# Hybrid transformer stack: windowed, latent and sparse attention, recurrent unit, MLPs

A Trainium2 kernel in Tile, and a series of changes to it. Each change is traced through the code, then its result is given.

The kernel keeps the residual stream as eight `[P, T]` blocks `x[c]` and runs through pooling, attention, LRU and MLP stages, each ending in a `residual` add out of PSUM. Matrix products run on the tensor engine into the eight slots of tag `ps`, with activations split into `hi` and `lo` parts. Evacuation and elementwise work go to the vector, scalar and GpSimd engines. The code is written as Python generators that `fl` interleaves at build time: `go` starts a task, and `wait` or `waitc` holds one until another is done. Tile adds the semaphores and hands out the slots, among them the `NB = 69` blocks of tag `b` and the single-slot tags of `cons`.

## The inputs

The reference program's inputs, by name, type and shape:

~~~text
x: float32 [1, 512, 1024]
e_norm_mix: float32 [1, 1024]
e_w_in: float32 [1, 1024, 1280]
e_sink: float32 [1, 8]
e_w_pool: float32 [1, 4, 128, 128]
e_pool_scale: float32 [1, 512]
e_w_out: float32 [1, 1024, 1024]
o_norm_mix: float32 [1, 1024]
o_w_in: float32 [1, 1024, 1440]
o_g_cq: float32 [1, 256]
o_w_uq: float32 [1, 256, 768]
o_g_ckv: float32 [1, 128]
o_w_ukv: float32 [1, 128, 1024]
o_conv_w: float32 [1, 4, 512]
o_conv_b: float32 [1, 512]
o_lru_wa: float32 [1, 2, 8, 64, 64]
o_lru_ba: float32 [1, 2, 512]
o_lru_wx: float32 [1, 2, 8, 64, 64]
o_lru_bx: float32 [1, 2, 512]
o_lru_lambda: float32 [1, 2, 512]
o_w_out: float32 [1, 1024, 1024]
norm_mlp: float32 [2, 1024]
w_mlp1: float32 [2, 1024, 4096]
w_mlp2: float32 [2, 4096, 1024]
final_norm: float32 [1024]
p_2: float32 [1, 1, 512, 256]
norm_mix_2: float32 [1, 1024]
w_in_2: float32 [1, 1024, 4114]
conv_w_2: float32 [1, 3, 256]
conv_b_2: float32 [1, 256]
cmp_pe_2: float32 [1, 2, 32, 64]
cmp_w1_2: float32 [1, 2, 2048, 64]
cmp_w2_2: float32 [1, 2, 64, 64]
w_out_2: float32 [1, 1024, 1024]
w_ple_gate_2: float32 [1, 1024, 1024]
w_ple_proj_2: float32 [1, 256, 1024]
norm_final_2: float32 [1024]
~~~

## The kernel

This version passes the check below. Parts that the changes do not touch are left out, as marked.

~~~python
import math
from contextlib import ExitStack
import numpy as np
import concourse.bass as bass
import concourse.tile as tile
from concourse import mybir
from concourse._compat import with_exitstack
F32 = mybir.dt.float32
F32R = mybir.dt.float32r
BF16 = mybir.dt.bfloat16
AF = mybir.ActivationFunctionType
ALU = mybir.AluOpType
AX = mybir.AxisListType
PSUM = bass.MemoryType.PSUM
P = 128
T = 512
D = 1024
NC = D // P
NQ = T // P
EPS = 1e-6
NEG = -1.0e30
_PRM = (
# ... lines 23 to 27 left out
_PO = {}
# ... lines 29 to 32 left out
NPRM = _n
_CST = (
# ... lines 35 to 38 left out
NKEEP = 324
_CO = {}
# ... lines 41 to 44 left out
NCST = _n
_WT = {}
_WN = []
def _wadd(name, cols):
    _WT[name] = len(_WN)
    _WN.append((name, cols))
# ... lines 51 to 84 left out
NWT = len(_WN)
_T_BLOCKS = (
# ... lines 87 to 95 left out
def _blk(w, cols, kcs):
    return w[:, cols].reshape(-1, P, len(cols))[kcs].transpose(1, 0, 2)
def _tile_of(w, blocks, kcs):
    return np.concatenate([_blk(w, b, kcs).reshape(P, -1) for b in blocks], axis=1)
def _vec(v):
    return np.asarray(v).reshape(-1, P).T
# ... lines 102 to 106 left out
    def cols(c0, n=P):
        return ar(c0, c0 + n)
# ... lines 109 to 113 left out
    def wout(name, wo, korder):
        for h, ks in enumerate(korder):
            for j in range(2):
                w[f"{name}{2 * h + j}"] = _tile_of(
                    wo, [cols(512 * j + 128 * b) for b in range(4)], ks)
# ... lines 119 to 175 left out
    def put(name, a):
        o, n = _PO[name]
        prm[:, o:o + n] = np.asarray(a).reshape(P, n)
# ... lines 179 to 204 left out
    def put(name, a):
        o, n = _CO[name]
        cst[:, o:o + n] = np.asarray(a, f32).reshape(P, n)
# ... lines 208 to 214 left out
    def rope(half):
        inv = (10000.0 ** (-(np.arange(half, dtype=f32) / f32(half)).astype(np.float64))).astype(f32)
        ang = (t[:, None] * inv[None, :]).astype(f32).astype(np.float64)
        j = r % (2 * half)
        sgn = np.where(j < half, -1.0, 1.0)
        return np.cos(ang)[:, j % half].T, np.sin(ang)[:, j % half].T * sgn[:, None]
# ... lines 221 to 249 left out
_TUNE = {
# ... lines 251 to 261 left out
class _Task:
    def __init__(self, gen, low):
        self.gen, self.low, self.due, self.done = gen, low, 0.0, False
class _Engine:
    def __init__(self, flow, eng, kind):
        self.flow, self.eng, self.kind = flow, eng, kind
        self.free = 0.0
        self.table = None
# ... lines 270 to 297 left out
        def call(*a, **k):
            fl = self.flow
            self.free = max(self.free, fl.now) + self.cost(name, a, k)
            fl.last = max(fl.last, self.free)
            return fn(*a, **k)
        return call
class _Flow:
    def __init__(self):
        self.now = 0.0
        self.last = 0.0
        self.phase("a")
        self.tasks = []
        self.pump = lambda: None
    def phase(self, name):
        self.__dict__.update(_TUNE[name])
    def go(self, gen, low=False):
        t = _Task(gen, low)
        t.due = self.now + 0.1
        self.tasks.append(t)
        return t
# ... lines 318 to 334 left out
    def idle(self, us=0.1):
        self.now += us
        self.chains()
# ... lines 338 to 394 left out
def _chain(*gens):
    for g in gens:
        yield from g
class _Act:
    def __init__(self):
        self.hi = self.lo = None
        self.done = False
@with_exitstack
def tile_hybrid(ctx: ExitStack, tc: tile.TileContext, wt, xT, pT, prm_d, cst_d, out):
    nc = tc.nc
    PE = nc.tensor
    E = mybir.EngineType
# ... lines 407 to 409 left out
    V, S, G = (_Engine(fl, e, k) for e, k in ((nc.vector, "V"), (nc.scalar, "S"), (nc.gpsimd, "G")))
    fl.engines = (V, S, G)
    cons = ctx.enter_context(tc.tile_pool(name="cons", bufs=1))
    wp = ctx.enter_context(tc.tile_pool(name="wp", bufs=1))
    bp = ctx.enter_context(tc.tile_pool(name="bp", bufs=1))
    sp = ctx.enter_context(tc.tile_pool(name="sp", bufs=1))
    pp = ctx.enter_context(tc.tile_pool(name="pp", bufs=1, space=PSUM))
    dp = ctx.enter_context(tc.tile_pool(name="dp", bufs=1, space=bass.MemoryType.DRAM))
    NB = 69
    TB = T + 16
    cnt = [0]
    def uid(s):
        cnt[0] += 1
        return f"{s}{cnt[0]}"
    def blk(name="b", dt=F32, n=T):
        return bp.tile([P, TB], dt, tag="b", bufs=NB, name=uid(name))[:, 0:n]
    def small(n, name="s", dt=F32):
        return sp.tile([P, n], dt, tag=f"s{n}", bufs=24, name=uid(name))
    held = dict(mm=0, sc=0, tr=0, av=0)
    banks = [0.0] * 8
    def bank(tag):
        spare = len(banks) - sum(1 for k in held if k != tag and not held[k])
        if held[tag] >= getattr(fl, tag) or spare < 1 or min(banks) > fl.now:
            return None
        banks.remove(min(banks))
        held[tag] += 1
        return pp.tile([P, T], F32, tag="ps", bufs=8, name=uid(tag))
    def take(tag):
        while (t := bank(tag)) is None:
            yield
        return t
    def takec(tag):
        while (t := bank(tag)) is None:
            yield 0.1
        return t
    def give(tag):
        banks.append(max(fl.now, fl.last) + 0.1)
        held[tag] -= 1
    def wait(*tasks):
        for t in tasks:
            while not t.done:
                yield
    def waitc(*tasks):
        for t in tasks:
            while not t.done:
                yield 0.1
    def f(ap):
        return ap.bitcast(F32)
    def mm(o, l, r, start, stop, us):
        PE.matmul(o, l, r, start=start, stop=stop, skip_group_check=True)
        fl.now += us
    def tr(o, i, idn):
        PE.transpose(o, i, idn)
        fl.now += 0.11
    def r_us(n):
        return max(n, 256) / 2370.0
    def first(*engines):
        return min(engines, key=lambda e: max(e[0].free, fl.now) + e[1])[0]
    def width(ap):
        n = 1
        for d in ap.shape[1:]:
            n *= d
        return n
    def copy(out, src, scale=None):
# ... lines 474 to 478 left out
        else:
            G.tensor_scalar(out, src, sc, 1.0, op0=ALU.mult, op1=ALU.mult)
    def tt(op, out, a, b, bias=None):
        n = width(out)
        if PSUM in (a.space, b.space):
            e = V
        else:
            e = first((V, 0.07 + n / 960.0), (G, 0.07 + n * 0.00227 + (fl.gt if bias is None else bias)))
        e.tensor_tensor(out, a, b, op=op)
    NRAW, NSPLIT, AHEAD = 4, 4, 3
    units, order = {}, []
    class Unit:
# ... lines 491 to 499 left out
        def load(self):
            if self.raw is None:
                self.raw = wp.tile([P, 1024], F32, tag="raw", bufs=NRAW, name=uid("wr"))
# ... lines 503 to 508 left out
        def keep(self):
            kept = dp.tile([2, P, self.n], F32, name=uid("wk"))
# ... lines 511 to 524 left out
        def fetch(self):
            self.hi = wp.tile([P, 1024], F32R, tag="whi", bufs=NSPLIT, name=uid("wh"))
            self.lo = wp.tile([P, 1024], F32R, tag="wlo", bufs=NSPLIT, name=uid("wl"))
# ... lines 528 to 533 left out
            def landed():
                while fl.now < t:
                    yield 0.1
                self.ready = self.n
            go(landed())
        def split(self):
# ... lines 540 to 542 left out
            self.hi = wp.tile([P, 1024], F32R, tag="whi", bufs=NSPLIT, name=uid("wh"))
            self.lo = wp.tile([P, 1024], F32R, tag="wlo", bufs=NSPLIT, name=uid("wl"))
# ... lines 545 to 556 left out
        def use(self, n):
            self.left -= n
            if self.left == 0:
                wl["split"] -= 1
    wl = {"raw": 0, "split": 0, "dma": 0.8, "due": 0}
    def unit(name, i):
        if (name, i) not in units:
            units[name, i] = Unit(name, i, 4 if name == "ein2" else 1)
        return units[name, i]
    def plan(*names):
        for nm in names:
            for i in range((_WN[_WT[nm]][1] + 1023) // 1024):
                order.append(unit(nm, i))
    ahead = []
    def keep_ahead(n, *names):
        us = iter([unit(nm, i) for nm in names for i in range((_WN[_WT[nm]][1] + 1023) // 1024)])
        def chain():
            for u in us:
                if u.task is None and u.raw is None:
                    ahead.append(u)
                    yield from u.keep()
        for _ in range(n):
            go(chain(), low=True)
# ... lines 580 to 602 left out
        def __init__(self, name):
            self.name = name
# ... lines 605 to 621 left out
    prm = cons.tile([P, NPRM], F32, name="prm")
# ... lines 623 to 632 left out
    cst = cons.tile([P, NKEEP], F32, name="cst")
    nc.sync.dma_start(cst, cst_d[:, 0:NKEEP])
    def C(name, n=None):
# ... lines 636 to 641 left out
        return t
    def PR(name, i=0, n=1):
        o, w = _PO[name]
        return prm[:, o + i:o + i + n]
    ident = C("ident")
    onec = cons.tile([P, 1], F32, name="onec")
    V.memset(onec, 1.0)
    nhalf = cons.tile([P, 4], F32, name="nhalf")
    V.memset(nhalf, -0.5)
    mb = cons.tile([P, 5 * 128 + 2 * 512], BF16, name="mb")
    def masks(*names):
        ts = [C(nm, 512) for nm in names]
        yield 18.0
        for nm, t in zip(names, ts):
            o = {"m_lo": 128, "m_d4": 640, "m_d16": 1152}[nm]
            V.tensor_copy(mb[:, o:o + 512], t)
            yield
# ... lines 659 to 662 left out
    def warm():
        z = blk("warm", BF16)
        V.memset(z, 0.0)
        ps = pp.tile([P, T], F32, tag="ps", bufs=8, name="warm")
        for i in range(11):
            PE.matmul(ps, z[:, 0:P], z, start=True, stop=True, skip_group_check=True)
# ... lines 669 to 677 left out
    def split_to(act, ps, scale=None):
        act.hi, act.lo = blk("hi", F32R), blk("lo", F32R)
        yield from split_ps(ps, act.hi, act.lo, scale)
        yield
        act.done = True
    def mm3g(ps, w, b, nk, mv, m=P, bw=P, base=0, cs=slice(0, T), keep=False):
        for k in range(nk):
            yield from wait(mv[k])
            yield from mm3(ps, w, base + (b * nk + k) * bw, mv[k], k == 0, k == nk - 1, m, bw, cs, keep)
    def mm3(ps, w, c, a, start, stop, m=P, bw=P, cs=slice(0, T), keep=False):
        us = 0.216 * (cs.stop - cs.start) / T
        wh, wlo = yield from w.at(c, bw, keep)
# ... lines 690 to 693 left out
    def powm(v):
        r = small(4, "pw")
        G.tensor_tensor(r, v, nhalf, op=ALU.pow)
        return r
    class Later:
        def __init__(self):
            self.t = None
            self.done = False
    class SumSq:
        def __init__(self, n):
            self.acc, self.n, self.done = None, n, False
            self.parts = []
        def add(self, src, scale=None):
            if not self.parts and self.acc is None:
                self.acc = go(self.total())
# ... lines 709 to 756 left out
    def rms(ss, n=D):
        r, o = Later(), Later()
        go(rstd_c(r, ss, n))
        go(bcast_c(o, r, "rb"))
        return r, o
# ... lines 762 to 802 left out
    BINS = {causal: ((3,), (0, 2), (1,)), full: ((0,), (1,), (2,), (3,)),
            band2: ((0, 1), (2, 3)), band3: ((0, 3), (1,), (2,))}
    TBINS = {causal: ((0,), (1, 3), (2,)), full: ((0,), (1,), (2,), (3,)),
             band2: ((0, 1), (2, 3)), band3: ((1,), (0, 3), (2,))}
    class Head:
        def __init__(self, passes, rng, masks, v, scale=1.0, nsink=None, sink=None, gate=None):
            self.passes, self.rng, self.masks, self.v = passes, rng, masks, v
            self.scale, self.nsink, self.sink, self.gate = scale, nsink, sink, gate
            self.done = False
            self.join = None
        def expo(self, qbs, ps):
            sc = self.scale
            for qb, o in qbs:
                n = self.pr[qb].shape[1]
                c = self.nm[:, qb:qb + 1]
                if sc == 1.0:
                    V.reduce_max(c, ps[:, o:o + n], axis=AX.X, negate=True)
# ... lines 820 to 824 left out
            for qb, o in qbs:
                n = self.pr[qb].shape[1]
                S.activation(self.pr[qb], ps[:, o:o + n], AF.Exp, bias=self.nm[:, qb:qb + 1], scale=sc,
                             accum_out=self.den[:, qb:qb + 1])
            give("sc")
            yield
        def score(self):
            self.nm, self.den = small(4, "nm"), small(4, "den")
            self.pr = [None] * NQ
            tasks = []
            for bn in BINS[self.rng]:
                t, o = blk("p"), 0
                ps = yield from take("sc")
                qbs = []
                for qb in bn:
                    k0, k1 = self.rng(qb)
                    self.pr[qb] = t[:, o:o + k1 - k0]
                    qbs.append((qb, o))
                    o += k1 - k0
                for i, (q, k) in enumerate(self.passes):
                    for qb, o in qbs:
                        k0, k1 = self.rng(qb)
                        mm(ps[:, o:o + k1 - k0], q[:, qb * P:(qb + 1) * P], k[:, k0:k1],
                           i == 0 and qb == bn[0], i == len(self.passes) - 1, r_us(k1 - k0))
                    if i == 0:
                        for where, m in self.masks.get(bn, ()):
                            mm(where(ps), identb, m, False, False, r_us(width(m)))
                tasks.append(go(self.expo(qbs, ps)))
                yield
            go(self.join(self, tasks) if self.join is not None else self.finish(tasks))
        def finish(self, tasks):
            yield from waitc(*tasks)
            if self.sink is not None:
                es = small(4, "es")
                S.activation(es, self.nm, AF.Exp, bias=self.sink, scale=1.0)
                yield
                V.tensor_add(self.den, self.den, es)
# ... lines 862 to 869 left out
        def weigh(self, w4):
            for qb in range(NQ):
                copy(self.pr[qb], self.pr[qb], w4[:, qb:qb + 1])
                yield
            self.done = True
# ... lines 875 to 886 left out
            def parts():
                yield from split_ps(pt[:, :o], hi[:, :o], lo[:, :o])
                give("tr")
                yield
# ... lines 891 to 916 left out
            def trs():
                for b in bins[1:]:
                    pts.update((yield from self.transposed(b)))
                    yield
# ... lines 921 to 923 left out
    def combine(po, dst):
        t = blk("cmb")
        copy(t[0:64], po[64:128])
        yield
        V.tensor_add(dst, po[0:64], t[0:64])
        give("av")
        yield
    def attend(jobs, ahead=2, streams=1):
        n = [0, 0]
        def scores():
            for ready, score, _ in jobs:
                while n[0] - n[1] >= ahead or (ready is not None and not ready()):
                    yield
                yield from score()
                n[0] += 1
        def applies(k):
            for i in range(k, len(jobs), streams):
                while n[0] <= i:
                    yield
                yield from jobs[i][2]()
                n[1] += 1
        return _both(*[applies(k) for k in range(streams)], scores())
    SC64 = 0.125
    def at(i, n=1, step=1):
        return lambda ps: ps.rearrange("p (a b) -> p a b", b=P)[:, i:i + step * (n - 1) + 1:step, :]
# ... lines 949 to 955 left out
    def step_masks(m):
        return {(3,): [(at(0, 4), cut(m))],
                (0, 2): [(at(0), cut(m[:, 3 * P:])), (at(1, 3), cut(m[:, P:]))],
                (1,): [(at(0, 2), cut(m[:, 2 * P:]))]}
    acts = lambda n=NC: [_Act() for _ in range(n)]
    def residual(c, ps, then=None, prev=None):
        if prev is not None:
            yield from waitc(prev)
        while fl.now < x_at[c]:
            yield 0.1
        tt(ALU.add, x[c], x[c], ps)
        give("mm")
        yield
# ... lines 969 to 987 left out
    def next_norm(gcol, *sums):
        h = acts()
        def then(c):
            go(split_to(h[c], x[c], gcol(c)))
            for ss, sc in sums:
                go(ss.add(x[c], None if sc is None else sc(c)))
            yield
        return h, then
    ss = SumSq(NC)
    h = acts()
    def start(c):
        while fl.now < x_at[c]:
            yield 0.1
        yield from split_to(h[c], x[c], PR("e_norm", c))
    def sums():
        for c in range(NC):
            yield from waitc(h[c])
            go(ss.add(x[c]))
    for c in range(NC):
        go(start(c))
# ... lines 1008 to 1011 left out
    def rope_tables():
        yield from waitc(rb)
        tt(ALU.mult, cosr, cosr, rb.t)
        tt(ALU.mult, sinr, sinr, rb.t)
        yield
        rp.done = True
    go(rope_tables())
    nsink = cons.tile([P, 8], F32, name="nsink")
    nmask = Later()
    def first_masks():
        yield from masks("m_lo")
        V.tensor_copy(mb[:, 0:128], ident)
        V.tensor_scalar(nsink, PR("sink", 0, 8), -1.0, None, op0=ALU.mult)
        yield
        nmask.done = True
    go(first_masks())
    def rope64(ps, then):
# ... lines 1029 to 1035 left out
        a, b_ = blk("ra"), blk("rbb")
        tt(ALU.mult, a, zs, cosr)
        yield
        V.tensor_mul(b_, ps2, sinr)
        give("tr")
        tt(ALU.add, a, a, b_)
        yield
        yield from then(a)
# ... lines 1044 to 1078 left out
    def pool_chain(g, ps, wpl):
# ... lines 1080 to 1089 left out
        while s < wd:
            nx = blk("us", n=TB)
            n -= s
            tt(ALU.add, nx[:, :n], cur[:, :n], cur[:, s:s + n])
            cur = nx
            s *= 2
# ... lines 1096 to 1108 left out
        def mul():
            ps2 = yield from take("mm")
            yield from mm3g(ps2, wpl, g, 1, [a])
            def evac():
                yield from split_to(yhl[g], ps2, PR("pscale", g))
                give("mm")
            go(evac())
        fill.insert(0, mul())
    fill = [q_blocks(), pooling(), out_proj("eout", yhl, 0)]
# ... lines 1118 to 1132 left out
    def job0(hd):
        st = {}
        def score():
            g = hd // 4
            q = qs[hd]
            st["h"] = Head([(q, ks[g][0]), (q, ks[g][1])], band3, band3_masks, lambda kb: v0[0](kb, g),
                           SC64, nsink=nsink[:, hd:hd + 1], sink=PR("sink", hd))
            return st["h"].score()
        return (lambda: hd in qs and 1 in ks and v0 and nmask.done, score,
# ... lines 1142 to 1145 left out
    ss = SumSq(NC)
    h, then = next_norm(lambda c: PR("n_mlp0", c), (ss, None))
    fill.append(out_proj("eout", yhl, 1, then))
    plan(*[f"m0_{t}_{g}_{i}" for g in range(4) for t in (1, 2) for i in range(4)])
    plan("oin0", "oin1", "lru", "oin4", "oin5", "oin2", "oin3", "ukv0", "uq0", "ukv1", "uq1",
         *[f"oout{i}" for i in range(4)])
    fl.finish(fill)
    def mlp(l, h, rb, then):
        for g in range(4):
            us = acts()
            for i in range(4):
                w = weights(f"m{l}_1_{g}_{i}")
                for b in range(2):
                    ps = yield from take("mm")
                    yield from mm3g(ps, w, b, NC, h)
                    def act(ps=ps, u=us[2 * i + b]):
                        yield from waitc(rb)
                        a = blk("ma")
                        V.scalar_tensor_tensor(a, ps, 0.0, rb.t, op0=ALU.max, op1=ALU.mult)
                        give("mm")
                        yield
                        u.hi, u.lo = blk("uh", F32R), blk("ul", F32R)
                        S.activation(u.hi, a, AF.Square)
                        tt(ALU.mult, a, a, a)
                        yield
                        tt(ALU.subtract, u.lo, a, f(u.hi))
                        yield
                        u.done = True
                    go(act())
            for i in range(4):
                w = weights(f"m{l}_2_{g}_{i}")
                for b in range(2):
                    ps = yield from take("mm")
                    yield from mm3g(ps, w, b, NC, us)
                    go(residual(2 * i + b, ps, then if g == 3 else None))
    xs = [dp.tile([NC, P, T], F32, name=f"xs{i}") for i in range(2)]
    def reload(i):
        def one(c):
            x[c] = blk("x")
            nc.sync.dma_start(x[c], xs[i][c])
            x_at[c] = fl.now + fl.rl
        return one
    r_, rb = rms(ss)
    ss = SumSq(NC)
    h2, then1 = next_norm(lambda c: PR("o_norm", c), (ss, None))
    def then(c):
        nc.sync.dma_start(xs[0][c], x[c])
        yield from then1(c)
    lam = PR("lam", 0, 8)
    s1 = lambda nm: cons.tile([P, 8], F32, name=nm)
    sp_a, sp_e, sp_z, sp_y, sp_s = (s1(f"sp{i}") for i in range(5))
    sp8, nsp8 = s1("sp8"), s1("nsp8")
    def softplus():
        V.tensor_scalar(sp_a, lam, -1.0, None, op0=ALU.mult)
        yield
        V.tensor_max(sp_e, sp_a, lam)
        yield
        S.activation(sp_e, sp_e, AF.Exp, scale=-1.0)
        yield
        V.tensor_scalar(sp_z, sp_e, 2.0, None, op0=ALU.add)
        yield
        V.reciprocal(sp_z, sp_z)
        yield
        V.tensor_mul(sp_z, sp_z, sp_e)
        yield
        V.tensor_mul(sp_y, sp_z, sp_z)
        V.memset(sp_s, 1.0 / 17.0)
        yield
        for k in (15, 13, 11, 9, 7, 5, 3, 1):
            V.tensor_mul(sp_s, sp_s, sp_y)
            yield
            V.tensor_scalar(sp_s, sp_s, 1.0 / k, None, op0=ALU.add)
            yield
        V.scalar_tensor_tensor(sp_s, sp_s, 2.0, sp_z, op0=ALU.mult, op1=ALU.mult)
        V.tensor_scalar(sp_a, sp_a, 0.0, None, op0=ALU.max)
        yield
        V.tensor_add(sp_s, sp_s, sp_a)
        yield
        V.tensor_scalar(sp8, sp_s, 8.0, None, op0=ALU.mult)
        V.tensor_scalar(nsp8, sp_s, -8.0, None, op0=ALU.mult)
        yield
    go(softplus())
    go(masks("m_d4", "m_d16"))
    fl.phase("b")
    keep_ahead(2, "oin0", "oin1", "lru", "oin4", "oin5", "oin2", "oin3", "ukv0", "uq0", "ukv1", "uq1",
                  *[f"oout{i}" for i in range(4)])
    fl.run(mlp(0, h, rb, then))
    h = h2
    r_t, rb = rms(ss)
    SC96 = 96.0 ** -0.5
    class Latent:
        def __init__(self, n, wname, nb, gname, scale):
            self.nb, self.gname, self.w = nb, gname, weights(wname)
            self.a = acts(nb)
            self.ss = SumSq(nb)
            self.r, self.b = Later(), Later()
            go(self.scales(n, scale))
            go(bcast_c(self.b, self.r))
        def blocks(self):
            for b in range(self.nb):
                ps = yield from take("mm")
                yield from mm3g(ps, self.w, b, NC, h)
                def evac(ps=ps, b=b):
                    t = go(self.ss.add(ps))
                    yield from split_to(self.a[b], ps, PR(self.gname, b))
                    yield from waitc(t)
                    give("mm")
                go(evac())
        def scales(self, n, scale):
            s = yield from self.ss.tok()
            yield from waitc(r_t)
            t = small(4, "lt")
            V.tensor_mul(t, r_t.t, r_t.t)
            V.scalar_tensor_tensor(t, s, 1.0 / n, t, op0=ALU.mult, op1=ALU.mult)
            give("tr")
            V.tensor_scalar(t, t, EPS, None, op0=ALU.add)
            yield
            q = powm(t)
            yield
            V.scalar_tensor_tensor(q, q, scale, r_t.t, op0=ALU.mult, op1=ALU.mult)
            yield 0.2
            self.r.t = q
            self.r.done = True
    tq, tk = (C("tqe"), C("tqo")), C("tk")
    kr, tqr = Later(), Later()
    def latents():
        yield from ckv.blocks()
        ps = yield from take("mm")
        yield from mm3g(ps, ckv.w, 1, NC, h)
        def evac():
            yield from waitc(rb)
            V.tensor_mul(tk, tk, rb.t)
            V.tensor_mul(tk, ps, tk)
            give("mm")
            yield
            t = blk("kr")
            S.activation(t[0:64], tk[64:128], AF.Copy)
            yield
            V.tensor_add(t[0:64], tk[0:64], t[0:64])
            yield
            S.activation(t[64:128], t[0:64], AF.Copy)
            kr.t = t
            yield
            kr.done = True
            yield from waitc(cq.b)
            for i in range(2):
                tt(ALU.mult, tq[i], tq[i], cq.b.t)
            yield
            tqr.done = True
        go(evac())
    qt, kt, vt = {}, {}, {}
    def mla_proj(i):
        wq, wkv = weights(f"uq{i}"), weights(f"ukv{i}")
        def kevac(ps, b):
            yield from waitc(ckv.b, kr)
            zs = [blk("kz"), blk("kz")]
            for j, z in enumerate(zs):
                r, o = slice(64 * j, 64 * j + 64), slice(64 - 64 * j, 128 - 64 * j)
                copy(z[o], kr.t[o])
                V.tensor_mul(z[r], ps[r], ckv.b.t[r])
# ... lines 1306 to 1327 left out
        for b in range(2):
# ... lines 1329 to 1337 left out
            go(vevac(ps, 2 * i + b))
    xcs, gelu = [Later() for _ in range(4)], [Later() for _ in range(4)]
    def xr_blocks(i):
        w = weights(f"oin{i}")
        for b in range(2):
            ps = yield from take("mm")
            yield from mm3g(ps, w, b, NC, h)
            def evac(ps=ps, c=2 * i + b):
                yield from waitc(rb)
                xp = blk("xp", n=TB)
                G.memset(xp[:, 0:2], 0.0)
                G.memset(xp[:, T + 2:T + 3], 0.0)
                V.tensor_mul(xp[:, 2:T + 2], ps, rb.t)
                give("mm")
                yield
                xc = blk("xc")
                S.activation(xc, xp[:, 0:T], AF.Identity, bias=PR("cb", c), scale=PR("cw", c))
                yield
                for j in range(1, 4):
                    V.scalar_tensor_tensor(xc, xp[:, j:j + T], PR("cw", 4 * j + c), xc,
                                           op0=ALU.mult, op1=ALU.add)
                yield
                a = _Act()
                yield from split_to(a, xc)
                xcs[c].t = (xc, a)
                xcs[c].done = True
            go(evac())
    def xg_blocks(i):
        w = weights(f"oin{2 + i}")
        for b in range(2):
            ps = yield from take("mm")
            yield from mm3g(ps, w, b, NC, h)
            def evac(ps=ps, c=2 * i + b):
                yield from waitc(rb)
                z, t = blk("gz"), blk("gt")
                V.tensor_mul(z, ps, rb.t)
                give("mm")
                yield "low"
                S.activation(t, z, AF.Square, scale=math.sqrt(0.044715))
                yield
                V.scalar_tensor_tensor(t, t, 1.0, z, op0=ALU.add, op1=ALU.mult)
                yield
                S.activation(t, t, AF.Tanh, scale=math.sqrt(2.0 / math.pi))
                yield
                V.scalar_tensor_tensor(z, t, 1.0, z, op0=ALU.add, op1=ALU.mult)
                yield
                gelu[c].t = z
                gelu[c].done = True
            go(evac())
    def lru():
        wlru = weights("lru")
        gates, ts = {}, []
        for c in range(4):
            yield from wait(xcs[c])
            for d in range(2):
                for t, bn in ((0, "ba"), (1, "bx")):
                    ps = yield from take("mm")
                    yield from mm3g(ps, wlru, c * 4 + d * 2 + t, 1, [xcs[c].t[1]])
                    def evac(ps=ps, k=(c, d, t), b=PR(bn, 4 * d + c)):
                        gates[k] = blk("sg")
                        S.activation(gates[k], ps, AF.Sigmoid, bias=b)
                        give("mm")
                        yield
                    ts.append(go(evac()))
        go(lru_chain(gates, ts), low=True)
    def lru_chain(gates, ts):
        yield from waitc(*ts)
        la = {}
        keys = [(c, d) for c in range(4) for d in range(2)]
        def decay(c, d):
            r = gates[c, d, 0]
            la[c, d], th = blk("la"), blk("lt")
            a = la[c, d]
            S.activation(a, r, AF.Exp, scale=nsp8[:, 4 * d + c:4 * d + c + 1])
            S.activation(th, r, AF.Tanh, scale=sp8[:, 4 * d + c:4 * d + c + 1])
            yield
            tt(ALU.mult, gates[c, d, 1], gates[c, d, 1], xcs[c].t[0])
            yield
            V.tensor_mul(r, a, a)
            yield
            V.scalar_tensor_tensor(r, r, 1.0, th, op0=ALU.add, op1=ALU.mult)
            yield
        tk = []
        for k in keys:
            tk.append(go(decay(*k), low=True))
            yield
        yield from waitc(*tk)
        for k in keys:
            S.activation(gates[k + (0,)], gates[k + (0,)], AF.Sqrt)
        yield
        def state(c):
            hs = []
            for d in range(2):
                b, ig, a = gates[c, d, 0], gates[c, d, 1], la[c, d]
                tt(ALU.mult, b, b, ig)
                if d == 0:
                    V.tensor_tensor_scan(ig, a, b, 0.0, ALU.mult, ALU.add)
                else:
                    V.tensor_tensor_scan(ig[:, ::-1], a[:, ::-1], b[:, ::-1], 0.0, ALU.mult, ALU.add)
                hs.append(ig)
                yield
            tt(ALU.add, hs[0], hs[0], hs[1])
            yield
            yield from waitc(gelu[c])
            y = blk("ly")
            V.scalar_tensor_tensor(y, hs[0], 0.5, gelu[c].t, op0=ALU.mult, op1=ALU.mult)
            yield
            yield from split_to(yhl[c], y)
        for c in range(4):
            go(state(c), low=True)
            yield
    def job1(hd):
        st = {}
        def score():
            (qh, ql), (kh, kl) = qt[hd], kt[hd]
            st["h"] = Head([(qh, kh), (ql, kh), (qh, kl)], full, {},
                           lambda kb: vt[hd // 2](kb, hd % 2))
            return st["h"].score()
        return (lambda: hd in qt and hd in kt and hd // 2 in vt, score,
                lambda: st["h"].apply(done=store(hd, 4)))
    yhl = acts()
    cq = Latent(256, "oin4", 2, "g_cq", SC96)
    ckv = Latent(128, "oin5", 1, "g_ckv", 1.0)
    fl.phase("c")
    fl.run(_chain(xr_blocks(0), xr_blocks(1), lru(), cq.blocks(), latents(), xg_blocks(0), xg_blocks(1)))
    fill.extend([mla_proj(1), out_proj("oout", yhl, 0, first=reload(0))])
    fl.run(mla_proj(0), fill, 0.0)
    fl.run(attend([job1(i) for i in range(8)], fl.ahead, fl.streams), fill, fl.share)
    ss = SumSq(NC)
    h, then = next_norm(lambda c: PR("n_mlp1", c), (ss, None))
    fill.append(out_proj("oout", yhl, 1, then))
    plan(*[f"m1_{t}_{g}_{i}" for g in range(4) for t in (1, 2) for i in range(4)])
    plan(*[f"tin{i}" for i in range(16)], "tout0", "tout1", "proj", "tout2", "tout3",
         *[f"gate{i}" for i in range(4)])
    fl.finish(fill)
    g12 = cons.tile([P, 8], F32, name="g12")
    V.tensor_mul(g12, PR("n_fin", 0, 8), PR("n_mix2", 0, 8))
    r_, rb = rms(ss)
    sa, sb = SumSq(NC), SumSq(NC)
    h2, then = next_norm(lambda c: g12[:, c:c + 1], (sa, None), (sb, lambda c: PR("n_fin", c)))
    fl.phase("d")
    keep_ahead(3, *[f"tin{i}" for i in range(16)], *[f"tout{i}" for i in range(4)], "proj",
               *[f"gate{i}" for i in range(4)])
    fl.run(mlp(1, h, rb, then))
    h = h2
    r1, r1b, r2, rb = Later(), Later(), Later(), Later()
    go(rstd_c(r1, sa, D))
    def second_norm():
        s = yield from sb.tok()
        yield from waitc(r1)
        t4 = small(4, "t4")
        V.tensor_mul(t4, r1.t, r1.t)
        V.scalar_tensor_tensor(t4, s, 1.0 / D, t4, op0=ALU.mult, op1=ALU.mult)
        give("tr")
        V.tensor_scalar(t4, t4, EPS, None, op0=ALU.add)
        yield
        q = powm(t4)
# ... lines 1495 to 1502 left out
    def spill():
        yield from waitc(r1b)
        for c in range(NC):
            t = blk("xr")
            V.scalar_tensor_tensor(t, x[c], PR("n_fin", c), r1b.t, op0=ALU.mult, op1=ALU.mult)
            nc.sync.dma_start(xs[1][c], t)
            yield
    go(spill())
    t_at = {nm: i for i, (nm, _) in enumerate(_T_BLOCKS)}
    def block(name):
        i = t_at[name]
        ps = yield from take("mm")
        yield from mm3g(ps, weights(f"tin{i // 2}"), i % 2, NC, h)
        return ps
# ... lines 1517 to 1527 left out
    def evac_to(ps, then, scale=None):
        def chain():
            z = yield from zevac(ps, scale)
            yield from then(z)
        return go(chain())
    def set_v(name):
        def then(z):
            env[name] = yield from v_stack(z)
        return then
    def set_z(name):
        def then(z):
            env[name] = z
            yield
        return then
    gt = cons.tile([P, 18, NQ], F32, name="gt")
    kch = cons.tile([P, 2, 32], F32R, name="kch")
    kcl = cons.tile([P, 2, 32], F32R, name="kcl")
    vcm = cons.tile([32, 2, 2, 64], F32R, name="vcm")
    wgate, fold = Later(), cons.tile([64, 18], F32, name="fold")
    def gate_weights():
# ... lines 1548 to 1555 left out
        yield
        tt(ALU.subtract, w[:, :, 32:64], raw, f(w[:, :, 0:32]))
        yield
        wgate.t = w
        wgate.done = True
    go(gate_weights())
    def gates():
        yield from wait(wgate)
        ps = yield from take("mm")
# ... lines 1565 to 1568 left out
        def chain():
# ... lines 1570 to 1577 left out
            yield
            S.activation(gt.rearrange("p j b -> p b j"), pt[:, 0:72].rearrange("p (b j) -> p b j", j=18), AF.Sigmoid)
            give("tr")
            yield
            env["gt"] = gt
        go(chain())
    def nsa_first():
        for nm, then in (("ks", lambda z: k_stacks(z, env["ks"])), ("vs", set_v("vs")),
                         ("kw", lambda z: k_stacks(z, env["kw"])), ("vw", set_v("vw"))):
            ps = yield from block(nm)
            evac_to(ps, then)
        yield from gates()
        yield from nsa_q(0)
        for nm in ("kc", "vc"):
            ps = yield from block(nm)
            evac_to(ps, set_z(nm))
    def nsa_q(i):
        ps = yield from block(f"nq{i}")
        evac_to(ps, lambda z: q_stacks(z, env["nq"], 2 * i), SC64)
    def compress():
        w2 = blk("w2", n=256)
        nc.sync.dma_start(w2, wt[_WT["cmp2"], :, 0:256])
        pe = PR("pe", 0, 64).rearrange("p (k a c) -> p k a c", k=2, a=2)
        hid = []
        for kv, nm in ((0, "kc"), (1, "vc")):
            w1 = []
            for i in range(2):
                w1.append(blk("w1"))
                c = 1024 * kv + 512 * i
                nc.sync.dma_start(w1[i], wt[_WT["cmp1"], :, c:c + 512])
            while nm not in env:
                yield
            src = env[nm]
            hs = blk("hs")
            ps = yield from take("tr")
            fgs = []
# ... lines 1614 to 1628 left out
            for c in range(16):
                mm(ps[0:64, 0:62], w1[c // 8][:, c % 8 * 64:c % 8 * 64 + 64],
                   fgs[c // 8][:, c % 8].rearrange("p g n -> p (g n)"), c == 0, c == 15, 0.11)
                if c % 4 == 3:
                    yield
            def act(ps=ps, hs=hs):
                S.activation(hs[0:64, 0:62], ps[0:64, 0:62], AF.Sigmoid)
                yield
                V.tensor_mul(hs[0:64, 0:62], hs[0:64, 0:62], ps[0:64, 0:62])
                give("tr")
                yield
            hid.append((hs, go(act())))
        kz = blk("kcz")
        V.memset(kz[:, 0:64], 0.0)
# ... lines 1643 to 1645 left out
        for g in range(2):
            hg = slice(31 * g, 31 * g + 31)
            mm(ps[:, 32 * g:32 * g + 31], w2[0:64, 0:128], hid[0][0][0:64, hg], True, True, 0.1)
            mm(ps2[0:31, 64 * g:64 * g + 64], hid[1][0][0:64, hg], w2[0:64, 128:192], True, True, 0.1)
# ... lines 1650 to 1667 left out
    def silus():
        ts = []
        zs = {}
        for n in zn:
            ps = yield from block(n)
            def keep(z, n=n):
                zs[n] = z
                yield
            ts.append(evac_to(ps, keep))
        yield from wait(*ts)
        def sig():
            ss_ = {}
            for n in zn:
                ss_[n] = blk("sz")
                S.activation(ss_[n], zs[n], AF.Sigmoid)
            for n in zn:
                yield
                tt(ALU.mult, ss_[n], ss_[n], zs[n])
                env[n] = ss_[n]
        go(sig())
    yhl = acts()
    def conv(c):
# ... lines 1690 to 1695 left out
        def chain():
# ... lines 1697 to 1699 left out
            G.memset(xp[:, 0:2], 0.0)
            tt(ALU.mult, xp[:, 2:T + 2], env[f"ac{c}"], env[f"ah{c}"])
            tt(ALU.mult, env[f"ab{c}"], env[f"ab{c}"], env[f"az{c}"])
            yield
            y = blk("cv")
            S.activation(y, xp[:, 0:T], AF.Identity, bias=PR("cb2", c), scale=PR("cw2", c))
            yield
            for j in (1, 2):
                V.scalar_tensor_tensor(y, xp[:, j:j + T], PR("cw2", 2 * j + c), y,
                                       op0=ALU.mult, op1=ALU.add)
            tt(ALU.mult, y, y, env[f"ab{c}"])
            yield
            yield from split_to(yhl[c], y)
        go(chain())
    def dil_proj():
        def set_dv(i):
            def then(z):
                env["dv"][i] = yield from v_stack(z)
            return then
# ... lines 1719 to 1726 left out
    def cmp_probs(g):
# ... lines 1728 to 1739 left out
        def chain():
# ... lines 1741 to 1746 left out
            yield
            S.activation(p3, p3, AF.Exp)
            yield
            V.reduce_sum(dn, p3, axis=AX.X)
# ... lines 1751 to 1755 left out
            V.tensor_mul(d3, d3, gg)
            tt(ALU.mult, p3, p3, dn.unsqueeze(2).to_broadcast([P, 12, 32]))
            yield
            env["pc", g] = p3
        go(chain())
    def nsa_jobs(hd):
        g, r = hd // 3, hd % 3
        st = {}
        def ready():
            return (3 * g + 2 if r == 0 else hd) in env["nq"] and "cmp" in env and "gt" in env \
                and 1 in env["ks"] and 1 in env["kw"] and "vs" in env and "vw" in env
# ... lines 1767 to 1781 left out
            def parts():
                yield from split_ps(pt[0:31], hi[0:31], lo[0:31])
                give("tr")
                yield
# ... lines 1786 to 1790 left out
        def gate_z(i, y):
            while f"nz{i}" not in env:
                yield 0.2
            tt(ALU.mult, y, y, env[f"nz{i}"])
            yield
        def app():
            yield from st[0].apply(last=False, before=cmp_apply)
            yield from st[1].apply(first=False, prev=st[0], done=store(hd, 2, gate_z))
        return (ready, score, app)
    yd = {}
    def dil_jobs(hh):
        heads = [None] * 3
        tasks, joined = [], []
        def join(hd_, ts):
            tasks.extend(ts)
            joined.append(hd_)
            if len(joined) < 3:
                return iter(())
            return weights3()
        def weights3():
            yield from waitc(*tasks)
            mn, tot = small(4, "mn"), small(4, "tot")
            V.tensor_tensor(mn, heads[0].nm, heads[1].nm, op=ALU.min)
            V.tensor_tensor(mn, mn, heads[2].nm, op=ALU.min)
            e = [small(4, "eg") for _ in range(3)]
            for g in range(3):
                V.tensor_sub(e[g], mn, heads[g].nm)
            yield
            for g in range(3):
                S.activation(e[g], e[g], AF.Exp)
            yield
            for g in range(3):
# ... lines 1823 to 1834 left out
        def job(g):
            hd = 2 * g + hh
            def score():
                rg, mk = ((band2, band2_masks), (causal, step_masks(m_d4)), (causal, step_masks(m_d16)))[g]
                q, k = env["dq"][hd], env["dk"][hd]
                heads[g] = Head([(q, k[0]), (q, k[1])], rg, mk, lambda kb: env["dv"][g](kb, hh))
                heads[g].join = join
                return heads[g].score()
            def done(po):
# ... lines 1844 to 1848 left out
                if yd[g][1] == 2:
                    tt(ALU.mult, y, y, env[f"dz{g}"])
                    yield
                    yield from split_to(yhl[5 + g], y)
# ... lines 1853 to 1856 left out
    def ple_proj():
# ... lines 1858 to 1863 left out
        for b in range(8):
            ps = yield from take("mm")
            yield from mm3g(ps, wj, b, 2, pl)
            def evac(ps=ps, b=b):
                pj[b].t = blk("pj")
                copy(pj[b].t, ps)
                give("mm")
                yield
                pj[b].done = True
# ... lines 1873 to 1877 left out
    def gate_blocks():
        for i in range(3):
            w = weights(f"gate{i}")
            for b in range(2):
                c = 2 * i + b
                ps = yield from take("mm")
                yield from mm3g(ps, w, b, NC, h)
                def evac(ps=ps, c=c):
                    s = blk("sg")
                    S.activation(s, ps, AF.Sigmoid)
                    give("mm")
                    yield
                    yield from waitc(pj[c])
                    tt(ALU.mult, s, s, pj[c].t)
                    tt(ALU.add, x[c], x[c], s)
                    yield
                    yield from sf.add(x[c])
                    z = blk("xg")
                    copy(z, x[c], PR("n_fin2", c))
                    yield
                    for t in range(2):
                        xg[NC * t + c].t = z
                        xg[NC * t + c].done = True
# ... lines 1901 to 1991 left out
_INS = ("wt", "xT", "pT", "prm", "cst")
def kernel(**inputs):
# ... lines 1994 to 1999 left out
    for name in _INS:
        a = np.ascontiguousarray(lay[name])
        arrays[f"in_{name}_dram"] = a
        args.append(nc.dram_tensor(f"in_{name}_dram", a.shape, mybir.dt.from_np(a.dtype),
                                   kind="ExternalInput").ap())
    args.append(nc.dram_tensor("out_0_dram", (T, D), F32, kind="ExternalOutput").ap())
# ... lines 2006 to 2010 left out
~~~

## The check

Each version is built for the chip and then run in the instruction-level simulator with its race detector on. The run must end, and the outputs must be finite and agree with the reference within bounds. A version can fail by a data race (a PSUM bank conflict among them), a semaphore race, a deadlock, NaN or inf, wrong values, a read of memory that it has not written, or a refusal by the build. The simulator fills memory that was never written with NaN and refuses most reads of bytes that still belong to an earlier tile. Tile gives a tile its slot at its first write; tiles of one tag take their slots in the order in which the code first writes them, while other ready work may be reordered; a deadlock over slots is found when the kernel is built.

## Change 1, to the kernel above

This one passes the check and is taken as given; later changes start from it.

~~~diff
--- before.py
+++ after.py
@@ -1194,7 +1194,7 @@
     lam = PR("lam", 0, 8)
     s1 = lambda nm: cons.tile([P, 8], F32, name=nm)
     sp_a, sp_e, sp_z, sp_y, sp_s = (s1(f"sp{i}") for i in range(5))
-    sp8, nsp8 = s1("sp8"), s1("nsp8")
+    sp8, nsp8, nsp16 = s1("sp8"), s1("nsp8"), s1("nsp16")
     def softplus():
         V.tensor_scalar(sp_a, lam, -1.0, None, op0=ALU.mult)
         yield
~~~

## Change 2, on top of change 1

~~~diff
--- before.py
+++ after.py
@@ -1223,9 +1223,10 @@
         yield
         V.tensor_scalar(sp8, sp_s, 8.0, None, op0=ALU.mult)
         V.tensor_scalar(nsp8, sp_s, -8.0, None, op0=ALU.mult)
+        V.tensor_scalar(nsp16, sp_s, -16.0, None, op0=ALU.mult)
         yield
     go(softplus())
-    go(masks("m_d4", "m_d16"))
+    go(masks("m_d16"))
     fl.phase("b")
     keep_ahead(2, "oin0", "oin1", "lru", "oin4", "oin5", "oin2", "oin3", "ukv0", "uq0", "ukv1", "uq1",
                   *[f"oout{i}" for i in range(4)])
@@ -1413,7 +1414,7 @@
             yield
             tt(ALU.mult, gates[c, d, 1], gates[c, d, 1], xcs[c].t[0])
             yield
-            V.tensor_mul(r, a, a)
+            S.activation(r, r, AF.Exp, scale=nsp16[:, 4 * d + c:4 * d + c + 1])
             yield
             V.scalar_tensor_tensor(r, r, 1.0, th, op0=ALU.add, op1=ALU.mult)
             yield
~~~

`softplus` now fills `nsp16`, `decay` computes its square term by an `Exp` of `r` instead of `a * a`, and the `masks` call names only `"m_d16"`. Two things are to be checked: whether `r` still holds the sigmoid gate when the second `Exp` reads it, and whether every column of `mb` that the attention masks read has been written.

`gates[c, d, 0]` is filled by `AF.Sigmoid`. In `decay` the first `Exp` and the `Tanh` read `r` and write the separate blocks `la` and `lt`, and the `tt` line writes only `gates[c, d, 1]`. The new `Exp` is therefore the first line to overwrite `r`, and with -16 it yields `a * a`. `nsp16` is written in the same step of `softplus` as `nsp8`. This place holds.

`mb` has 5 * 128 + 2 * 512 = 1664 columns. `first_masks` fills 0:128 from `ident` and, through `masks("m_lo")`, 128:640. The call `masks("m_d16")` fills 1152:1664. The dictionary in `masks` puts `"m_d4"` at 640, and no call names it now, so 640:1152 has no writer.

Its reader remains: in `dil_jobs`, `g` equal to 1 selects `(causal, step_masks(m_d4))`. `score` then issues `mm(where(ps), identb, m, False, False, r_us(width(m)))` on those columns, for bin `(3,)` first. That matmul streams bytes of `mb` that were never written.

Verdict: it reads memory that it has not written, or goes out of bounds.

Result: the version read memory that it had not written, or went out of bounds.

~~~text
RuntimeError: Attempt to read data for sbuf tensor mb_108 (id: 20) accessed memory that's uninitialized
~~~

## Change 3, on top of change 1

~~~diff
--- before.py
+++ after.py
@@ -1223,6 +1223,7 @@
         yield
         V.tensor_scalar(sp8, sp_s, 8.0, None, op0=ALU.mult)
         V.tensor_scalar(nsp8, sp_s, -8.0, None, op0=ALU.mult)
+        V.tensor_scalar(nsp16, sp_s, -16.0, None, op0=ALU.mult)
         yield
     go(softplus())
     go(masks("m_d4", "m_d16"))
@@ -1413,7 +1414,7 @@
             yield
             tt(ALU.mult, gates[c, d, 1], gates[c, d, 1], xcs[c].t[0])
             yield
-            V.tensor_mul(r, a, a)
+            S.activation(r, r, AF.Exp, scale=nsp16[:, 4 * d + c:4 * d + c + 1])
             yield
             V.scalar_tensor_tensor(r, r, 1.0, th, op0=ALU.add, op1=ALU.mult)
             yield
~~~

`softplus` now fills `nsp16` with -16 times `sp_s`, and `decay` overwrites `r` with an `Exp` scaled by it instead of with `a * a`. Two things are to be checked: whether `r` still holds the sigmoid gate when that `Exp` reads it, after `a` and `th` are taken, and whether `nsp16` is written before any `decay` task reads it.

`evac` writes `gates[c, d, 0]` with `AF.Sigmoid`, and `lru_chain` starts no `decay` before `yield from waitc(*ts)`. Inside `decay`, the `Exp` into `a` and the `Tanh` into `th` read `r` and write other blocks, and the `tt` line writes `gates[c, d, 1]`. Other tasks use other keys. So the new line reads the sigmoid and overwrites it in place with `exp(-16 s r)`, the square of `a = exp(-8 s r)`. The exponent is never positive, so nothing overflows, and `a` itself stays intact for the scan. Tile orders the write behind the two earlier reads and ahead of the vector line that follows.

In `softplus`, the writes of `sp8`, `nsp8` and `nsp16` stand in one step with no `yield` between them. Everything issued before that step is as in the version it starts from, where `decay` reads `nsp8` in its first step. `nsp16` is thus written wherever `nsp8` is. `4 * d + c` runs over 0 to 7 of its eight columns, and its name is its own in `cons`.

Verdict: it passes the check.

Result: the version passed the check.

## Change 4, on top of change 1

~~~diff
--- before.py
+++ after.py
@@ -1194,7 +1194,7 @@
     lam = PR("lam", 0, 8)
     s1 = lambda nm: cons.tile([P, 8], F32, name=nm)
     sp_a, sp_e, sp_z, sp_y, sp_s = (s1(f"sp{i}") for i in range(5))
-    sp8, nsp8, nsp16 = s1("sp8"), s1("nsp8"), s1("nsp16")
+    sp4, nsp4, nsp8, hba, hbx = (s1(nm) for nm in ("sp4", "nsp4", "nsp8", "hba", "hbx"))
     def softplus():
         V.tensor_scalar(sp_a, lam, -1.0, None, op0=ALU.mult)
         yield
@@ -1221,8 +1221,11 @@
         yield
         V.tensor_add(sp_s, sp_s, sp_a)
         yield
-        V.tensor_scalar(sp8, sp_s, 8.0, None, op0=ALU.mult)
+        V.tensor_scalar(sp4, sp_s, 4.0, None, op0=ALU.mult)
+        V.tensor_scalar(nsp4, sp_s, -4.0, None, op0=ALU.mult)
         V.tensor_scalar(nsp8, sp_s, -8.0, None, op0=ALU.mult)
+        V.tensor_scalar(hba, PR("ba", 0, 8), 0.5, None, op0=ALU.mult)
+        V.tensor_scalar(hbx, PR("bx", 0, 8), 0.5, None, op0=ALU.mult)
         yield
     go(softplus())
     go(masks("m_d4", "m_d16"))
@@ -1386,41 +1389,40 @@
             go(evac())
     def lru():
         wlru = weights("lru")
-        gates, ts = {}, []
+        gates, la, tk = {}, {}, []
         for c in range(4):
             yield from wait(xcs[c])
             for d in range(2):
-                for t, bn in ((0, "ba"), (1, "bx")):
+                ts = []
+                for t, hb in ((0, hba), (1, hbx)):
                     ps = yield from take("mm")
                     yield from mm3g(ps, wlru, c * 4 + d * 2 + t, 1, [xcs[c].t[1]])
-                    def evac(ps=ps, k=(c, d, t), b=PR(bn, 4 * d + c)):
+                    def evac(ps=ps, k=(c, d, t), b=hb[:, 4 * d + c:4 * d + c + 1]):
                         gates[k] = blk("sg")
-                        S.activation(gates[k], ps, AF.Sigmoid, bias=b)
+                        S.activation(gates[k], ps, AF.Tanh, bias=b, scale=0.5)
                         give("mm")
                         yield
                     ts.append(go(evac()))
-        go(lru_chain(gates, ts), low=True)
-    def lru_chain(gates, ts):
+                tk.append(go(decay(c, d, ts, gates, la)))
+        go(lru_chain(gates, la, tk), low=True)
+    def decay(c, d, ts, gates, la):
         yield from waitc(*ts)
-        la = {}
+        yield "low"
+        r = gates[c, d, 0]
+        la[c, d], th = blk("la"), blk("lt")
+        a = la[c, d]
+        i = slice(4 * d + c, 4 * d + c + 1)
+        S.activation(a, r, AF.Exp, scale=nsp4[:, i], bias=nsp4[:, i])
+        S.activation(th, r, AF.Tanh, scale=sp4[:, i], bias=sp4[:, i])
+        yield
+        V.scalar_tensor_tensor(gates[c, d, 1], gates[c, d, 1], 1.0, xcs[c].t[0], op0=ALU.add, op1=ALU.mult)
+        yield
+        S.activation(r, r, AF.Exp, scale=nsp8[:, i], bias=nsp8[:, i])
+        yield
+        V.scalar_tensor_tensor(r, r, 1.0, th, op0=ALU.add, op1=ALU.mult)
+        yield
+    def lru_chain(gates, la, tk):
         keys = [(c, d) for c in range(4) for d in range(2)]
-        def decay(c, d):
-            r = gates[c, d, 0]
-            la[c, d], th = blk("la"), blk("lt")
-            a = la[c, d]
-            S.activation(a, r, AF.Exp, scale=nsp8[:, 4 * d + c:4 * d + c + 1])
-            S.activation(th, r, AF.Tanh, scale=sp8[:, 4 * d + c:4 * d + c + 1])
-            yield
-            tt(ALU.mult, gates[c, d, 1], gates[c, d, 1], xcs[c].t[0])
-            yield
-            V.tensor_mul(r, a, a)
-            yield
-            V.scalar_tensor_tensor(r, r, 1.0, th, op0=ALU.add, op1=ALU.mult)
-            yield
-        tk = []
-        for k in keys:
-            tk.append(go(decay(*k), low=True))
-            yield
         yield from waitc(*tk)
         for k in keys:
             S.activation(gates[k + (0,)], gates[k + (0,)], AF.Sqrt)
~~~

The LRU gates become `Tanh` of half the input, with constants rescaled in `softplus`, and each `decay` starts from `lru` once its two gates are issued. Two things are to be checked: whether the scale of `gates[c, d, 1]` agrees with the 0.5 that `state` applies, and whether the `NB` slots of tag `b` suffice with `la` and `lt` first written earlier.

`AF.Tanh` at `scale=0.5` with a halved bias gives twice the sigmoid minus one, so adding 1.0 makes `gates[c, d, 1]` twice the gated input. The 0.5 in `state` already cancels the two that `z * (1 + t)` leaves in `gelu[c].t`, so `y` would come out doubled. That fault needs a run. For tag `b`, the eight decays still make eight `la` and eight `lt` beside sixteen gates; the diff adds no block.

The build stops in `softplus`. `s1` passes only `name=nm`, and its five tiles `sp0` to `sp4` live together in `cons` with `bufs=1`, so the name serves as the tag. `sp_s` is the one named `sp4`, and the new tile `sp4` takes the same tag, which has one slot.

`V.memset(sp_s, 1.0 / 17.0)` takes that slot, which is freed only after the last reader of `sp_s`. One reader is `V.tensor_scalar(sp4, sp_s, 4.0, None, op0=ALU.mult)`, which is also the first write of the new tile and needs the slot. The write waits for the release, the release waits for the write, and the build deadlocks.

Verdict: it deadlocks.

Result: the version deadlocked.

~~~text
DeadlockException: Deadlock detected!
Tile sp4_1745 (needed by I-2029, InstTensorScalarPtr from kernel.py::302) is waiting for a slot of tag 'sp4' (without tag= or offset=, a tile's tag is its name) of pool 'cons' (bufs=1); all of that tag's slots are held by sp4_1744.
If the tiles on a line above must be live at the same time, raise bufs= for their tag or give some of them another tag.
  line 2008, in kernel: with _tile.TileContext(nc) as tc:
~~~
